# A change to a kernel

A Trainium2 kernel in raw Bass. Each change is traced through the code before it is run; then its result is given, and at the end why.

## The inputs

From the reference program:

~~~python
D_MODEL = 2048
BATCH = 1
SEQ = 256
DEPTH = 1
HEAD_DIM = 64
Q_CHUNK = 128
A_CONFIGS = ((128, 1), (512, 4), (2048, 16))
N_A_GROUPS = len(A_CONFIGS)
A_HEADS_PER_GROUP = 4
A_HEADS = N_A_GROUPS * A_HEADS_PER_GROUP
A_BLOCK = 128
B_HEADS = 8
MOBA_BLOCK = 256
MOBA_TOPK = 3
C_KV_HEADS = 3
C_GROUP = 4
C_HEADS = C_KV_HEADS * C_GROUP
CMP_STRIDE = 16
CMP_LEN = 2 * CMP_STRIDE
CMP_HIDDEN = 128
SLC_BLOCK = 64
SLC_TOPN = 16
WIN = 512
FORCE_SCORE = 1e9
N_HEADS = A_HEADS + B_HEADS + C_HEADS
MIX_WIDTH = N_HEADS * HEAD_DIM
A_WIDTH = 3 * A_HEADS * HEAD_DIM
B_WIDTH = 3 * B_HEADS * HEAD_DIM
C_Q_WIDTH = C_HEADS * HEAD_DIM
C_KV_WIDTH = 6 * C_KV_HEADS * HEAD_DIM
C_GATE_WIDTH = 3 * C_HEADS
IN_WIDTH = A_WIDTH + B_WIDTH + C_Q_WIDTH + C_KV_WIDTH + C_GATE_WIDTH
D_FF = 5632
CONV_WIDTH = 3
N_BUCKETS = 32
T5_MAX_DIST = 2048
EPS = 1e-6
NEG = -1e30
Q_SCALE = HEAD_DIM ** -0.5
PLE_DIM = 256
RMS_EPS = 1e-6
N_HEADS_2 = 16
QK_NOPE_DIM = 128
QK_ROPE_DIM = 64
Q_BLOCK = 128
def setup_inputs(seed=0):
    out = dict(first_inputs(seed))
    for name, value in second_inputs(seed + 1).items():
        if name != "x":
            out[name + "_2"] = value
    return out
def setup_inputs(seed=0):
    import zlib
    import numpy as np
    out = dict(_drawn_inputs(seed))
    spreads = {}
    factors = {'b_gate_2': 8.0,
     'q_norm_2': 4.885,
     'kv_norm_2': 3.661,
     'b_rg_a_2': 64.0,
     'b_rg_x_2': 63.598,
     'ple_norm_2': 25.015,
     'conv_b_2': 5.594,
     'ffn_norm_2': 2.708}
    for name, (base, spread) in spreads.items():
        noise = np.random.default_rng([zlib.crc32(name.encode()), seed]).standard_normal(out[name].shape)
        drawn = base * np.exp(spread * noise) if base else spread * noise
        out[name] = __import__('jax').numpy.asarray(drawn.astype(out[name].dtype))
    for name, factor in factors.items():
        out[name] = (out[name] * factor).astype(out[name].dtype)
    return out
~~~

## The kernel

This version passes the check below. Parts that the changes do not touch are left out, as marked.

~~~python
import concourse.bass as bass
from concourse import mybir
from contextlib import ExitStack
S = 256
# ... lines 5 to 11 stand in the diff
VEC = [("norm_attn", 16), ("norm_mlp", 16), ("norm_final", 16), ("attn_norm_2", 16), ("q_norm_2", 6),
       ("kv_norm_2", 4), ("ffn_norm_2", 16), ("ple_norm_2", 16), ("final_norm_2", 16), ("conv_w", 264),
# ... lines 14 to 16 left out
def offsets(table):
    at, out = 0, {}
# ... lines 19 to 26 left out
        self.sem, self.n, self.at = sem, 0, at
    def up(self, key=None, by=1):
        self.n += by
        if key is not None:
            self.at[key] = (self.sem, self.n)
        return self.sem, by
    def now(self):
        return self.sem, self.n
class Waits:
    def __init__(self, eng):
        self.eng, self.seen = eng, {}
    def wait_ge(self, sem, value):
        if value > self.seen.get(id(sem), 0):
            self.seen[id(sem)] = value
            self.eng.wait_ge(sem, value)
class Quiet:
    def then_inc(self, sem, by):
        return self
# ... lines 45 to 50 left out
class Slot:
    def __init__(self, ap, mark=None):
        self.ap, self.mark, self.free = ap, mark, []
class Ring:
    def __init__(self, slots):
        self.slots, self.i = slots, 0
    def next(self):
        s = self.slots[self.i % len(self.slots)]
        self.i += 1
        return s
def program(nc, D, out):
    fp32, f32r = mybir.dt.float32, mybir.dt.float32r
    u32, i32 = mybir.dt.uint32, mybir.dt.int32
    ALU, ACT, AX = mybir.AluOpType, mybir.ActivationFunctionType, mybir.AxisListType.X
    base = ExitStack()
    def keep(name, cols, dt=fp32):
        return base.enter_context(nc.sbuf_tensor(name, [128, cols], dt))
    def tiles(ap):
        return ap.rearrange("p (k t) -> p k t", t=S)
    XT = tiles(keep("XT", 16 * S)[:, :])
    hcat = keep("hcat", 32 * S, f32r)[:, :].rearrange("p (k c t) -> p k c t", c=2, t=S)
    H = hcat[:, :, 0, :], hcat[:, :, 1, :]
    raw_sb = keep("raw", NRAW * COLS)
    sph, spl = keep("sph", NSPL * COLS, f32r), keep("spl", NSPL * COLS, f32r)
    vec, cst, ones, nrm, sqs = (
        keep("vec", NVEC), keep("cst", NCST), keep("ones", 128), keep("nrm", 2 * S), keep("sqs", 2 * S))
    banks = [base.enter_context(nc.psum_tensor(f"ps{i}", [128, 512], fp32)) for i in range(8)]
    at = {}
    def mark(name):
        return Mark(base.enter_context(nc.semaphore(name)), at)
    P, A, V, G = mark("pe_done"), mark("act_done"), mark("dve_done"), mark("pool_done")
    x_in = [mark(f"x_in{c}") for c in range(4)]
    cst_in, vec_in, small_in, toe_out = mark("cst_in"), mark("vec_in"), mark("small_in"), mark("toe_out")
# ... lines 84 to 93 stand in the diff
    PP, PS, PT, PO = Ring(bank[0:2]), Ring(bank[2:4]), Ring(bank[4:6]), Ring(bank[6:8])
    SQ = Ring([Slot(sqs[:, i * S:(i + 1) * S]) for i in range(2)])
# ... lines 96 to 101 left out
    def cc(name):
        a, b = COFF[name]
        return cst[:, a:b]
    names, lins = [0], {}
# ... lines 106 to 108 left out
    def allocator(stack):
        def alloc(cols, dt=fp32):
            return stack.enter_context(nc.sbuf_tensor(f"t_{new()}", [128, cols], dt))[:, :]
        return alloc
    steps, pieces = [], []
    def step(*s):
        steps.append(s)
# ... lines 116 to 118 left out
        for _ in gen:
            pass
    def piece(src, cut=1, view=None, after=()):
        n, parts = src.free_size(), src.shape[0]
        pieces.append({"src": src, "view": view or (lambda ap: ap[0:parts, 0:n]), "after": list(after),
                       "cut": cut, "n": n})
        return len(pieces) - 1
    flip = [0]
    def turn():
        flip[0] ^= 1
        return "A" if flip[0] else "V"
    def linT(srcs, x, xk, kind, n=0, ks=None, made=None, **more):
        s = PP.next()
        L = {"id": new(), "form": "T", "kind": kind, "n": n, "x": x, "xk": xk, "o": [s.ap[:, 0:S]],
             "before": [list(s.free)], "parts": [], **more}
        lins[L["id"]] = L
        kt = sum(w.free_size() // 128 for w in srcs)
        L["ks"], k = list(ks or range(kt)), 0
        for q, src in enumerate(srcs):
            p, nk = piece(src), src.free_size() // 128
            L["parts"].append((p, k, nk))
            k += nk
            L["kt"] = kt
            step("take", p)
            step("lin", L, q, 0)
            step("give", p)
            if k == kt:
                L["end"] = [("used", p)]
                L["xt"] = xt[n] if kind in ("res", "pg") else None
                step("evac", L, 0)
                s.free = [("fr" if kind in ("fy2", "pg", "cmpkv") else "ev", L["id"], 0)]
                if made:
                    made(0, ("ev", L["id"], 0))
            yield
    def linN(srcs, x, xk, cols, kind, n=0, pool=(), made=None, **more):
        two = [PP.next(), PP.next()]
        L = {"id": new(), "form": "N", "kind": kind, "n": n, "x": x, "xk": xk, "cols": cols,
             "o": [s.ap[:, 0:cols] for s in two], "before": [list(s.free) for s in two], "parts": [], **more}
        lins[L["id"]] = L
        kt = sum(w.free_size() // cols for w in srcs)
        L["kt"], k = kt, 0
        for q, src in enumerate(srcs):
            p, nk = piece(src, 2 if q in pool else 1), src.free_size() // cols
            L["parts"].append((p, k, nk))
            step("take", p)
            for i in range(2):
                step("lin", L, q, i)
                if k + nk == kt:
                    L["end"] = [("mm", L["id"]), ("used", p)]
                    step("evac", L, i)
                    two[i].free = [("ev", L["id"], i)]
                    if made:
                        made(i, ("ev", L["id"], i))
            step("give", p)
            k += nk
            yield
    def halved(w, n):
        h = w.shape[2] // 2
        return [w[n, :, 0:h], w[n, :, h:2 * h]]
    def squares(src, nkt, ring=None):
        s = PS.next()
        return {"id": new(), "src": src, "nkt": nkt, "k": 0, "slot": s, "before": list(s.free), "ring": ring or SQ}
    def sq(Q, key):
        b = Q["ring"].next()
        step("sq", Q, Q["k"], key, b.ap, list(b.free))
        b.free = [("sqm", Q["id"], Q["k"])]
        Q["k"] += 1
    def rmsnorm(src, gain, nkt, keys, NT, pair=None, dst=None, first=0, sums=None, then=None):
        Q = sums or squares(src, nkt, NT)
# ... lines 188 to 192 left out
        made, late = [], []
# ... lines 194 to 217 left out
        def made(i, key):
            xt[n] = key
# ... lines 220 to 222 left out
    xt = [("x", c // 4) for c in range(16)]
    st = ExitStack()
    al = allocator(st)
# ... lines 226 to 232 left out
    SB = Ring([Slot(al(S)) for _ in range(7)])
    PB = Ring([Slot(al(S)) for _ in range(3)])
    NT = Ring(PB.slots + SB.slots[0:2])
# ... lines 236 to 255 left out
        s.free = [("toe_sb", v)]
    tb = [None] * 24
    def make_bias(head, slot, after=()):
# ... lines 259 to 270 left out
    def to_q(n, slot, after=()):
        def made(_, key):
            tq[slot] = key
        return linT(halved(D["w_in"], n), H, ht, "q", n, made=made, slot=slot, after=list(after))
    def to_k(w, n, slot, after=()):
        def made(_, key):
            tk[slot] = key
        return linT(halved(w, n), H, ht, "k", n, made=made, slot=slot, after=list(after))
    def to_v(n, at_, after=()):
        def made(i, key):
            tv[at_, i] = tv[at_ + 128, i] = key
# ... lines 282 to 296 left out
        s.free = [("hid", br)]
        hid_free[:] = [("cw2", br)]
        o.free = [("cmp", br)]
# ... lines 300 to 329 left out
        s.free = [("pct", i)]
# ... lines 331 to 354 left out
        now = [None]
# ... lines 356 to 384 left out
        parts = []
# ... lines 386 to 399 left out
            for n, tile in enumerate(job["tiles"]):
# ... lines 401 to 447 left out
        step("halves", ("os", tile), H, tile, oT[:, tile, :], [ot[tile]] + h_free)
# ... lines 449 to 463 left out
    sums = squares(XT, 16)
# ... lines 465 to 471 left out
    al = allocator(st)
    share(5, 2, 1)
    FF = []
    for _ in range(2):
        f = al(16 * S, f32r).rearrange("p (k c t) -> p k c t", c=2, t=S)
        FF.append(Slot((f[:, :, 0, :], f[:, :, 1, :])))
# ... lines 478 to 483 stand in the diff
        for m in (n, 44 + n):
            b = CA.next()
            go(linT(halved(D["w_up"], m), H, h2, "up", m, made=lambda i, key, b=b: got.append((b, key)),
                    buf=b.ap, bfree=list(b.free)))
        (a_buf, a_key), (g_buf, g_key) = got
        step("glu", n, a_buf.ap, g_buf.ap, a_key, g_key)
# ... lines 490 to 495 stand in the diff
        for n in range(16):
            go(residual([D["w_down"][n, :, c * COLS:c * COLS + m * 128]], f.ap, keys, n))
# ... lines 498 to 500 left out
        f.free = [("P", f"down{c}")]
    before = None
    for c in range(6):
        f, keys = FF.next(), []
# ... lines 505 to 511 left out
        before = (c, f, keys)
    sums = squares(XT, 16)
    down(*before, sums)
    again = squares(XT, 16, NT)
    xt = rmsnorm(XT, "norm_final", 16, xt, NT, dst=XT, sums=sums, then=again)
# ... lines 517 to 519 left out
    al = allocator(st)
# ... lines 521 to 524 left out
    al = allocator(st2)
# ... lines 526 to 530 left out
    SB = Ring([Slot(al(S)) for _ in range(4)])
    PB = Ring([Slot(al(S)) for _ in range(3)])
# ... lines 533 to 535 left out
        b.free = [(e, "block2") for e in "PAVG"]
    RS = Ring([Slot([al(S) for _ in range(4)]) for i in range(2)])
    RO = Ring([Slot(al(S)) for _ in range(2)])
    NT = Ring([Slot(Y[:, i, :]) for i in range(10, 16)])
# ... lines 540 to 543 left out
        def made(_, key):
            lt[k] = key
# ... lines 546 to 575 left out
        rw.free = [("rg", j)]
        s.free = [("rec_r", j)]
        yt[j] = ("y", j)
        sr.free = [yt[j]]
# ... lines 580 to 586 left out
    to = [None] * 16
# ... lines 588 to 591 left out
        keys, after = [], list(hb.free)
        def made(i, key):
            keys.append(key)
# ... lines 595 to 638 left out
    al = allocator(st2)
# ... lines 640 to 654 left out
        g.free = [gk[1]]
# ... lines 656 to 666 left out
        g.free = [gk[1]]
        step("halves", ("ms", n), OQ, n, M[:, n, :], [gk[1], ("P", "oq")])
        tms.append(("ms", n))
    sums = squares(XT, 16)
    for n in range(16):
        go(residual(halved(D["w_out_2"], n), OQ, tms, n))
        if n:
            sq(sums, xt[n - 1])
    step("fence", "peer")
# ... lines 676 to 695 stand in the diff
    til = al(32).bitcast(u32).rearrange("p (c k) -> p c k", c=2)
# ... lines 697 to 706 stand in the diff
    def to_pq(n):
        def made(_, key):
# ... lines 709 to 729 stand in the diff
        step("score", n, s.ap, list(s.free), tpq[2 * h:2 * h + 2], b.ap, list(b.free))
        s.free = [("sc", n)]
# ... lines 732 to 736 left out
        b.free = [("top", tag)]
        yield 2 * n
    def select(n):
        b = SC.slots[0]
        for c in range(2):
            yield from top16((n, c), tvl[:, c, :], til[:, c, :], b.ap[:, c * 128:(c + 1) * 128], 128, ("sc", n))
        b.free = [("top", (n, 1))]
        step("cand", n)
        yield from top16((n, 2), bv, bc, cand.rearrange("p a b -> p (a b)"), 256, ("cand", n))
        step("split_c", n)
        for c in range(2):
            step("pick_i", n, c)
# ... lines 749 to 771 stand in the diff
                while spent * count < total * n:
                    cost = next(side, None)
                    if cost is None:
                        break
                    spent += cost
# ... lines 777 to 864 stand in the diff
        g = GB.next()
# ... lines 866 to 868 left out
        g.free = [xt[n]]
# ... lines 870 to 877 left out
        made = []
# ... lines 879 to 924 left out
    def done(key):
        return at.get(key, (None, 0)) if counting[0] or key is None else at[key]
# ... lines 927 to 930 left out
    def sync_program(e, q):
# ... lines 932 to 940 left out
        for s in steps:
# ... lines 942 to 948 left out
            elif k == "toe":
                a, b = TOE[s[1]]
                q.wait_ge(*done(("toe_sb", s[1])))
                e.dma_start(D["toe"][a:b, :], toe[0:b - a, s[1], :]).then_inc(*toe_out.up(("toe", s[1]), 16))
            elif k == "load_rw":
# ... lines 954 to 956 left out
                e.dma_start(ap, D["w_rg"][j]).then_inc(*rw_in[m].up(("rw", j), 16))
            elif k == "load_sk":
# ... lines 959 to 971 stand in the diff
                _, c, key = s
                q.wait_ge(*done(key))
                e.dma_start(out[512 * c:512 * c + 512, :].rearrange("(k p) t -> p k t", p=128),
                            fin[:, 4 * c:4 * c + 4, :]).then_inc(*out_done.up(("out", c), 16))
        q.wait_ge(*done(("out", 3)))
    def tensor_program(e, q):
        for s in steps:
            k = s[0]
            if k == "lin":
                _, L, part, i = s
# ... lines 982 to 1104 left out
            elif k == "back":
# ... lines 1106 to 1108 left out
                for n, u in enumerate(job["parts"]):
# ... lines 1110 to 1118 left out
                    for b in range(i + 1):
                        ins = e.matmul(u["out"], lhsT=u["v"][b], rhs=u["pb"].ap[:, b * 128:(b + 1) * 128],
                                       start=br is None and b == 0, stop=br != 0 and b == i)
                    ins.then_inc(*P.up(("o", job["id"], n)))
            elif k == "rec":
# ... lines 1124 to 1127 left out
                    q.wait_ge(*done(x))
# ... lines 1129 to 1143 stand in the diff
                q.wait_ge(*done(("sk",)))
                for x in before:
                    q.wait_ge(*done(x))
                for c in range(2):
                    m = 2 * h + c
                    q.wait_ge(*done(keys[c]))
                    ins = e.matmul(ap[:, c * 128:(c + 1) * 128], lhsT=pq[:, m, i * 128:(i + 1) * 128],
                                   rhs=sk[:, m * 128:(m + 1) * 128], start=True, stop=True)
                ins.then_inc(*P.up(("score", n)))
            elif k == "embed":
                _, c, j, p, ap, before = s
                a = spl_ap[pieces[p]["spl"]]
                q.wait_ge(*done(("lo", p)))
                for x in before:
                    q.wait_ge(*done(x))
                for n in range(2):
# ... lines 1160 to 1177 stand in the diff
            if kind == "q":
                q.wait_ge(*done(L["end"][i]))
                for x in L["after"]:
                    q.wait_ge(*done(x))
                e.activation(qT[:, L["slot"], :], o, ACT.Copy, scale=0.125).then_inc(*A.up(ev))
            elif kind == "v" and L["eng"][i] == "A":
                q.wait_ge(*done(L["end"][i]))
# ... lines 1185 to 1229 left out
            elif kind == "yr":
# ... lines 1231 to 1235 left out
                e.activation(Y[:, n, :], Y[:, n, :], ACT.Tanh, scale=0.7978845608028654).then_inc(*A.up(("yr3", n)))
            elif kind == "sig":
                q.wait_ge(*done(L["end"][i]))
                q.wait_ge(*done(("vec",)))
# ... lines 1240 to 1245 stand in the diff
                    q.wait_ge(*done(x))
                e.activation(L["g"], o, ACT.Sigmoid).then_inc(*A.up(("fr", L["id"], 0)))
        for s in steps:
# ... lines 1249 to 1344 left out
            elif k == "mla_o" and s[4] == "A":
                _, h, ap, key, eng, after = s
                q.wait_ge(*done(key))
# ... lines 1348 to 1363 stand in the diff
                for x in before:
                    q.wait_ge(*done(x))
                e.activation(b, ap[:, 0:256], ACT.Copy).then_inc(*A.up(("sc", n)))
            elif k == "expert":
                n = s[1]
                i, h = heads_order[n]
# ... lines 1370 to 1381 stand in the diff
                e.activation(emb[:, 4 * c + j, :], ap[:, 0:S], ACT.Copy).then_inc(*A.up(("emb", 4 * c + j)))
            mark_here(A, "A", s)
# ... lines 1384 to 1389 stand in the diff
            v = src.rearrange("p (n r) -> p r n", r=16)
            for a in range(2):
                pe = peT[0:64, kind, 16 * a:16 * a + 16].unsqueeze(2).to_broadcast([64, 16, 15])
                ins = e.tensor_tensor(tpe[0:64, 16 * a:16 * a + 16, kv, :], v[:, :, a:a + 15], pe, ALU.add)
                ins.then_inc(*V.up(("win", what)))
        def evac(L, i):
            kind, n, o, ev = L["kind"], L["n"], L["o"][i], ("ev", L["id"], i)
# ... lines 1397 to 1405 left out
                e.tensor_copy(vN[:, i, L["at"]:L["at"] + 256], o).then_inc(*V.up(ev))
# ... lines 1407 to 1431 left out
                e.tensor_copy(L["dst"], o).then_inc(*V.up(ev))
# ... lines 1433 to 1436 left out
                e.tensor_copy(L["dst"][:, i, :], o).then_inc(*V.up(ev))
# ... lines 1438 to 1442 left out
                e.tensor_tensor(L["dst"], o, cc("cos"), ALU.mult).then_inc(*V.up())
                e.tensor_tensor(L["sw"], L["sw"], cc("sin"), ALU.mult).then_inc(*V.up())
                q.wait_ge(*V.now())
                e.tensor_tensor(L["dst"], L["dst"], L["sw"], ALU.add).then_inc(*V.up(ev))
# ... lines 1447 to 1483 left out
        for s in steps:
# ... lines 1485 to 1514 left out
                e.tensor_tensor(N["pair"][1][:, n, :], o, N["pair"][0][:, n, :].bitcast(fp32), ALU.subtract
                                ).then_inc(*V.up(("nl", N["id"], n)))
# ... lines 1517 to 1622 left out
                        e.tensor_scalar(b, b, c[:, 7:8], job["gate"], ALU.mult, ALU.mult
                                        ).then_inc(*V.up(("p", id_, n)))
# ... lines 1625 to 1732 left out
            elif k == "pick_i":
# ... lines 1734 to 1742 left out
                e.tensor_reduce(e1[:, 16 * c:16 * c + 16], oh[c], AX, ALU.add).then_inc(*V.up(("e1", n, c)))
            elif k == "expert":
                n = s[1]
                i, h = heads_order[n]
                hs = slice(16 * h, 16 * h + 16)
                g = gat[:, i, hs]
                q.wait_ge(*done(("e1", n, 1)))
# ... lines 1750 to 1757 stand in the diff
                q.wait_ge(*done(("ge", n)))
# ... lines 1759 to 1807 stand in the diff
            if k == "split" and pieces[s[1]]["cut"] == 2:
                p = pieces[s[1]]
                h, l = spl_ap[p["spl"]]
# ... lines 1811 to 1854 stand in the diff
        block = base.enter_context(nc.Block())
# ... lines 1856 to 1870 left out
def constants():
# ... lines 1872 to 1875 left out
    ident = np.eye(128, dtype=f)
    mask = np.where(np.arange(256)[None, :] <= 128 + p[:, None], 0.0, NEG).astype(f)
    half = 32
# ... lines 1879 to 1883 left out
    end = np.arange(15) * 16 + 31
# ... lines 1885 to 1891 stand in the diff
    large = 16 + (np.log(nf / f(16)) / f(math.log(2048 / 16)) * f(16)).astype(np.int32)
# ... lines 1893 to 1899 left out
def layout(inp):
    import numpy as np
    g = {k: np.asarray(v) for k, v in inp.items()}
    def tiles(w, c=128):
        k, n = w.shape
        return np.ascontiguousarray(w.reshape(k // 128, 128, n // c, c).transpose(2, 1, 0, 3)).reshape(
            n // c, 128, (k // 128) * c)
# ... lines 1907 to 1932 left out
    at = 0
    for name, n in (("w_cq", 768), ("w_ckv", 512), ("w_kr", 64), ("w_xr", 2048),
                       ("w_yr", 2048), ("w_ga", 2048), ("w_gr", 2048)):
        part = w[:, at:at + n]
# ... lines 1937 to 1945 left out
    for name in ("w_attn_o", "w_rnn_o", "w_out", "w_peer_q", "w_ple_gate", "w_ple_proj"):
        d[name + ("_2" if name == "w_out" else "")] = tiles(g[name + "_2"][0])
    d["w_ple_proj"] = np.ascontiguousarray(
# ... lines 1949 to 1958 stand in the diff
    import numpy as np
    import concourse.bacc as bacc
    from concourse.bass_utils import run_bass_kernel_spmd as run
    nc = bacc.Bacc("TRN2", target_bir_lowering=False, num_devices=1)
# ... lines 1963 to 1970 stand in the diff
    r = run(nc, [arrays], core_ids=[0])
    return np.ascontiguousarray(r.results[0]["out_0"].T)[None]
~~~

## The check

Each version is built for the chip and then run in the instruction-level simulator with its race detector on. The run must end, and the outputs must be finite and agree with the reference within bounds. A version can fail by a data race, a semaphore race, a deadlock, NaN or inf, wrong values, a read of memory that it has not written, or a refusal by the build. The simulator fills memory that was never written with NaN and refuses most reads of bytes that still belong to an earlier tile.

## Change 1, to the kernel above

~~~diff
--- before.py
+++ after.py
@@ -5,7 +5,6 @@
 NRAW = 5
 NSPL = 4
 COLS = 1024
-UD = 1536
 NEG = -1e30
 LOW = -3.0e38
 THREE = ((0, 0), (0, 1), (1, 0))
@@ -84,10 +83,10 @@
     raw_in = [mark(f"raw_in{i}") for i in range(NRAW)]
     rw_in = [mark(f"rw_in{i}") for i in range(2)]
     sk_in, pp_in, out_done = mark("sk_in"), mark("pp_in"), mark("out_done")
-    dense_out = [mark(f"dense_out{i}") for i in range(2)]
-    rows_in = [mark(f"rows_in{i}") for i in range(16)]
-    vrow_in = [mark(f"vrow_in{i}") for i in range(5)]
-    pick_in = [mark(f"pick_in{i}") for i in range(6)]
+    zero_out = mark("zero_out")
+    park_out = [mark(f"park_out{i}") for i in range(2)]
+    gate_out = [mark(f"gate_out{i}") for i in range(2)]
+    gated_in_ = [mark(f"gated_in{i}") for i in range(3)]
     raw_ap = [raw_sb[:, i * COLS:(i + 1) * COLS] for i in range(NRAW)]
     spl_ap = [(sph[:, i * COLS:(i + 1) * COLS], spl[:, i * COLS:(i + 1) * COLS]) for i in range(NSPL)]
     bank = [Slot(b[:, :]) for b in banks]
@@ -478,6 +477,8 @@
     FF = Ring(FF)
     CA = Ring([Slot(al(S)) for _ in range(6)])
     NT = Ring([Slot(al(S)) for _ in range(5)])
+    zero = al(1024)
+    step("zero", zero)
     h2 = rmsnorm(XT, "norm_mlp", 16, xt, NT, pair=H, sums=sums)
     def up(n, f, k, keys, before):
         got = []
@@ -490,6 +491,8 @@
         g_buf.free = [("glu", n)]
         step("halves", ("ff", n), f.ap, k, a_buf.ap, [("glu", n)] + before)
         a_buf.free = [("ff", n)]
+        if n < 32:
+            step("clear", n, zero, ("ff", n))
         keys.append(("ff", n))
     def down(c, f, keys, sums=None):
         m = len(keys)
@@ -676,20 +679,24 @@
     st2.close()
     st.close()
     outer, st = ExitStack(), ExitStack()
-    emb = tiles(allocator(outer)(16 * S))
+    ppq = allocator(outer)(4 * S, f32r).rearrange("p (k c t) -> p k c t", c=2, t=S)
+    PQ = ppq[:, :, 0, :], ppq[:, :, 1, :]
     al = allocator(st)
     share(4, 1, 3)
-    sk = al(2048)
-    UT = 2048 - UD
-    xn = al(2 * UT).rearrange("p (i c) -> p i c", i=2)
-    acc = al(2048)
-    pqs = al(16 * S)
-    pq = tiles(pqs)
-    eidx, epos = (al(256).bitcast(i32).rearrange("p (i k) -> p i k", i=2) for _ in range(2))
-    gat, actv, elem = (al(256).rearrange("p (i k) -> p i k", i=2) for _ in range(3))
+    work = al(6144)
+    sk, pq = work[:, 0:2048], tiles(work[:, 2048:6144])
+    acc = al(4096).rearrange("p (i c) -> p i c", i=2)
+    epos = al(256).bitcast(i32).rearrange("p (i k) -> p i k", i=2)
+    gat = al(256).rearrange("p (i k) -> p i k", i=2)
     SC = Ring([Slot(al(256))])
     s2 = Ring([Slot(al(256)) for _ in range(2)])
-    ST = Ring([Slot(al(512), i) for i in range(2)])
+    ST = Ring([Slot(al(1024).rearrange("p (g t) -> p g t", t=S), i) for i in range(2)])
+    CB = Ring([Slot(al(S)) for _ in range(3)])
+    CQ = []
+    for _ in range(4):
+        f = al(2 * S, f32r).rearrange("p (c t) -> p c t", c=2)
+        CQ.append(Slot((f[:, 0, :], f[:, 1, :])))
+    CQ = Ring(CQ)
     cand = al(256).rearrange("p (a b) -> p a b", a=16)
     oh = [al(256).rearrange("p (a b) -> p a b", a=16) for _ in range(2)]
     tvl, tfl = (al(32).rearrange("p (c k) -> p c k", c=2) for _ in range(2))
@@ -697,10 +704,9 @@
     bv, bf, e1 = al(16), al(32), al(32)
     bc, bd = al(16).bitcast(u32), al(32).bitcast(u32)
     hsm = al(8)
-    n5 = tiles(al(UT // 128 * S))
-    big = [al(2048) for _ in range(3)]
+    ppT = [al(S) for _ in range(2)]
     NT = Ring([Slot(pq[:, i, :]) for i in range(5)])
-    t_n5 = rmsnorm(XT, "ffn_norm_2", 16, xt, NT, pair=H, dst=n5, first=UD // 128, sums=sums)
+    t_n5 = rmsnorm(XT, "ffn_norm_2", 16, xt, NT, pair=H, sums=sums)
     step("load_sk")
     step("mark", "pq")
     tpq = [None] * 16
@@ -709,21 +715,17 @@
             tpq[n] = key
         return linT(halved(D["w_peer_q"], n), H, t_n5, "copy", n, made=made, dst=pq[:, n, :],
                     after=[("P", "pq"), ("V", "pq")], eng="A")
-    stored = {}
-    def dense(c):
-        def made(i, key):
-            b = ST.next()
-            step("store", c, i, key, lins[key[1]], b.ap, b.mark, list(b.free))
-            b.free = [("dense", c, i)]
-            stored[b.mark] = ("dense", c, i)
-        return linN([D["u_dense"][c, :, j:j + COLS] for j in range(0, 4 * UD, COLS)], H, t_n5, 512, "none", c,
-                    (2,), made=made)
-    def natural(i):
-        s = PT.next()
-        step("natural", i, s.ap, list(s.free), t_n5[UD // 128:])
-        s.free = [("xn", i)]
-    heads_order = [(i, h) for i in range(2) for h in range(8)]
-    tpart = {}
+    now = [None]
+    def scores_of(e):
+        if e % 4 == 0:
+            now[0] = ST.next()
+        b = now[0]
+        def made(_, key):
+            if e % 4 == 3:
+                step("park", e // 4, b.ap, b.mark, key)
+                b.free = [("park", e // 4)]
+        return linT(halved(D["u_dense"], e), H, t_n5, "gelu", e, made=made, dst=b.ap[:, e % 4, :], after=list(b.free))
+    heads_order = [(i, h) for h in range(8) for i in range(2)]
     def score(n):
         i, h = heads_order[n]
         s, b = PS.next(), SC.next()
@@ -749,23 +751,15 @@
             yield 768
         step("expert", n)
         yield 768
-    per = 2048 // UT
-    rows_u = Ring([Slot(b[:, j * UT:(j + 1) * UT], n * per + j) for n, b in enumerate(big + [acc]) for j in range(per)])
-    slot_of = {}
-    def experts_in(n):
-        for k in range(16):
-            if 0 <= n < 16:
-                s = slot_of[n, k]
-                step("dot", n, k, s.ap)
-                s.free = [("dot", n, k)]
-            if 0 <= n + 1 < 16:
-                s = slot_of[n + 1, k] = rows_u.next()
-                step("urow", n + 1, k, s.ap, s.mark, list(s.free))
-            yield UT if n >= 0 else 0
-    def together(main, side):
+        step("scatter", n)
+    def heads_in():
+        for n in range(16):
+            score(n)
+            yield from select(n)
+    def together(main, side, share_of):
         spent, n = 0, 0
-        total = 256 * UT + 16 * (5 * 512 + 3 * 768)
-        count = sum(m[1] for m in main)
+        total = 16 * (5 * 512 + 3 * 768)
+        count = share_of * sum(m[1] for m in main)
         for gen, _ in main:
             for _ in gen:
                 n += 1
@@ -777,88 +771,65 @@
         go(side)
     go(to_pq(0))
     go(to_pq(1))
-    for i in range(2):
-        natural(i)
-    def heads_in():
-        for n in range(18):
-            if n < 16:
-                score(n)
-            if n:
-                yield from experts_in(n - 2)
-            if n < 16:
-                yield from select(n)
-    main = [(to_pq(n), 2) for n in (2, 3)]
-    for n in range(7):
-        main += [(to_pq(2 * n + j), 2) for j in (4, 5) if n < 6] + [(dense(n), UD // 256)]
-    main += [(dense(n), UD // 256) for n in range(7, 32)]
-    together(main, heads_in())
-    written = list(stored.values())
-    rows_v = Ring([Slot(b, j) for j, b in enumerate([pqs[:, 0:2048], pqs[:, 2048:4096]] + big)])
-    for n, b in enumerate(rows_v.slots):
-        b.free = [("score", 15)] if n < 2 else [("dot", 15, 15)]
-    vslot = {}
-    def pick(n, k):
-        step("pick", n, k, 2 + k // 4 if n == 0 else n % 2, written)
-    def fetch(g):
-        if g < 256:
-            s = vslot[g] = rows_v.next()
-            step("vrow", g, s.ap, s.mark, list(s.free))
-    def experts_out(n):
-        parts = 1 if n else 4
-        w = 16 // parts
-        for k in range(16):
-            if k % w == 0:
-                step("coef", n, k, w)
-            s = vslot[16 * n + k]
-            step("axpy", n, k, s.ap, k // w * w, merged)
-            s.free = [("axpy", n, k)]
-            fetch(16 * n + k + len(rows_v.slots))
-            if n < 15 and k < 8:
-                pick(n + 1, 2 * k)
-                pick(n + 1, 2 * k + 1)
-    ppT = [o.rearrange("p a b -> p (a b)") for o in oh]
-    step("mark", "n5")
-    def embedding():
-        step("load_pp")
-        for k in range(2):
-            step("halves", ("pp", k), H, k, ppT[k], [("pp_in",), ("P", "n5")])
-        for c in range(4):
-            p = piece(D["w_ple_proj"][c])
+    together([(to_pq(n), 2) for n in range(2, 16)] + [(scores_of(e), 2) for e in range(128)], heads_in(), 0.6)
+    step("load_pp")
+    for k in range(2):
+        step("halves", ("pp", k), PQ, k, ppT[k], [("pp_in",)])
+    GA = Ring([Slot([work[:, 2048 * i + 1024 * j:2048 * i + 1024 * j + 1024].rearrange("p (g t) -> p g t", t=S)
+                     for j in range(2)], i) for i in range(3)])
+    for b in GA.slots:
+        b.free = [("score", 15)]
+    group = {}
+    def gated_in(g):
+        if g < 32:
+            b = group[g] = GA.next()
+            step("gated_in", g, b.ap, b.mark, list(b.free))
+    gated_in(0)
+    gated_in(1)
+    before = [list(s.free) for s in bank]
+    step("mark", "u_done")
+    for e in range(128):
+        if e % 4 == 0:
+            gated_in(e // 4 + 2)
+        b, t, c = group[e // 4], CB.next(), CQ.next()
+        step("gated", e, [x[:, e % 4, :] for x in b.ap], t.ap, list(t.free), c.ap, list(c.free))
+        b.free = [("gm", e)]
+        t.free = [("c", e)]
+        for half in range(2):
+            p = piece(D["peer_v"][128 * e:128 * e + 128, COLS * half:COLS * half + COLS])
             step("take", p)
-            for j in range(4):
-                s = PP.next()
-                step("embed", c, j, p, s.ap, list(s.free))
-                s.free = [("emb", 4 * c + j)]
+            step("values", e, half, p, c.ap, before if e == 0 else [])
             step("give", p)
-    def merge(i):
-        sums = squares(XT, 16) if i else None
-        for c in range(16):
-            s = PT.next()
-            step("merge", i, c, s.ap, list(s.free), xt[c])
-            xt[c] = ("merge", i, c)
-            s.free = [xt[c]]
-            if i and c:
-                sq(sums, xt[c - 1])
-        return sums
-    merged = [("dot", 15, 15)]
-    for k in range(len(rows_v.slots)):
-        fetch(k)
-    for k in range(16):
-        pick(0, k)
-    for n in range(16):
-        experts_out(n)
-        if n == 0:
-            embedding()
-        if n % 8 == 7:
-            sums = merge(n // 8)
-            merged = [("tr", n // 8, 15)]
+        c.free = [("used", p)]
+    for half in range(2):
+        for i in range(2):
+            for cb in (2 * half, 2 * half + 1):
+                step("summed", i, cb, bank[4 * i + cb].ap, turn(), p - 1 + half)
+                bank[4 * i + cb].free = [("sum", i, cb)]
+    sums = squares(XT, 16)
+    for c in range(16):
+        s = PT.next()
+        step("merge", c, s.ap, list(s.free), xt[c])
+        xt[c] = ("merge", c)
+        s.free = [xt[c]]
+        if c:
+            sq(sums, xt[c - 1])
     fence()
     st.close()
     st = ExitStack()
     al = allocator(st)
+    emb = tiles(al(16 * S))
     GB = Ring([Slot(al(S)) for _ in range(3)])
     NT = Ring([Slot(al(S)) for _ in range(6)])
     fin = tiles(al(16 * S))
+    for c in range(4):
+        p = piece(D["w_ple_proj"][c])
+        step("take", p)
+        for j in range(4):
+            s = PP.next()
+            step("embed", c, j, p, s.ap, list(s.free))
+            s.free = [("emb", 4 * c + j)]
+        step("give", p)
     n6 = rmsnorm(XT, "ple_norm_2", 16, xt, NT, pair=H, sums=sums)
     sums = squares(XT, 16)
     for n in range(16):
@@ -959,13 +930,14 @@
                 for x in "PAVG":
                     q.wait_ge(*done((x, "peer")))
                 e.dma_start(sk, D["subkeys"]).then_inc(*sk_in.up(("sk",), 16))
-            elif k == "store":
-                _, c, i, key, L, ap, m, before = s
+            elif k == "park":
+                _, g, ap, m, key = s
                 q.wait_ge(*done(key))
-                e.dma_start(D["dense"][i * 128:(i + 1) * 128, 512 * c:512 * c + 512], ap
-                            ).then_inc(*dense_out[m].up(("dense", c, i), 16))
+                e.dma_start(D["park"][512 * g:512 * g + 512].rearrange("(g p) t -> p g t", p=128), ap
+                            ).then_inc(*park_out[m].up(("park", g), 16))
             elif k == "load_pp":
-                q.wait_ge(*done(("gate", 15)))
+                for x in "PAVG":
+                    q.wait_ge(*done((x, "peer")))
                 e.dma_start(ppT[0], D["pT"][0:128]).then_inc(*pp_in.up(None, 16))
                 e.dma_start(ppT[1], D["pT"][128:256]).then_inc(*pp_in.up(("pp_in",), 16))
             elif k == "result":
@@ -1129,15 +1101,6 @@
                 e.matmul(ap[:, 0:S], lhsT=rw[:, 0:128], rhs=xc, start=True, stop=True)
                 e.matmul(ap[:, S:2 * S], lhsT=rw[:, 128:256], rhs=xc, start=True, stop=True
                          ).then_inc(*P.up(("rg", j)))
-            elif k == "natural":
-                _, i, ap, before, keys = s
-                q.wait_ge(*done(("cst",)))
-                for x in before:
-                    q.wait_ge(*done(x))
-                for n in range(UT // 128):
-                    q.wait_ge(*done(keys[n]))
-                    ins = e.transpose(ap[:, n * 128:(n + 1) * 128], n5[:, n, i * 128:(i + 1) * 128], cc("ident"))
-                ins.then_inc(*P.up(("nat", i)))
             elif k == "score":
                 _, n, ap, before, keys, _, _ = s
                 i, h = heads_order[n]
@@ -1160,18 +1123,37 @@
                     q.wait_ge(*done(("pp", n)))
                     for x, y in THREE:
                         ins = e.matmul(ap[:, 0:S], lhsT=a[x][:, j * 256 + n * 128:j * 256 + n * 128 + 128],
-                                       rhs=H[y][:, n, :], start=n + x + y == 0, stop=n == 1 and x == 1)
+                                       rhs=PQ[y][:, n, :], start=n + x + y == 0, stop=n == 1 and x == 1)
                 ins.then_inc(*P.up(("used", p) if j == 3 else ("emb_mm", 4 * c + j)))
+            elif k == "values":
+                _, n, half, p, c, before = s
+                v = spl_ap[pieces[p]["spl"]]
+                q.wait_ge(*done(("cl", n)))
+                q.wait_ge(*done(("lo", p)))
+                for bank_free in before:
+                    for x in bank_free:
+                        q.wait_ge(*done(x))
+                for i in range(2):
+                    for cb in range(2):
+                        for x, y in THREE:
+                            ins = e.matmul(bank[4 * i + 2 * half + cb].ap, lhsT=c[x][:, i * 128:(i + 1) * 128],
+                                           rhs=v[y][:, 512 * cb:512 * cb + 512], start=n + x + y == 0,
+                                           stop=n == 127 and x == 1)
+                ins.then_inc(*P.up(("used", p)))
             elif k == "merge":
-                _, i, c, ap, before, _ = s
-                q.wait_ge(*done(("axpy", 8 * i + 7, 15)))
+                _, c, ap, before, _ = s
                 for x in before:
                     q.wait_ge(*done(x))
-                e.transpose(ap[:, 0:128], acc[:, c * 128:(c + 1) * 128], cc("ident")).then_inc(*P.up(("tr", i, c)))
+                for i in range(2):
+                    q.wait_ge(*done(("sum", i, c // 4)))
+                    ins = e.transpose(ap[:, i * 128:(i + 1) * 128], acc[:, i, c * 128:(c + 1) * 128], cc("ident"))
+                ins.then_inc(*P.up(("tr", c)))
             mark_here(P, "P", s)
             if k == "fence":
                 for x in "AVG":
                     q.wait_ge(*done((x, s[1])))
+                if s[1] == "block2":
+                    q.wait_ge(*done(("clear", 31)))
     def scalar_program(e, q):
         def evac(L, i):
             kind, n, o, ev = L["kind"], L["n"], L["o"][i], ("ev", L["id"], i)
@@ -1240,6 +1222,11 @@
                 for x in L["gfree"]:
                     q.wait_ge(*done(x))
                 e.activation(L["g"], o, ACT.Sigmoid, bias=vcol("b_gate_2", L["col"])).then_inc(*A.up(ev))
+            elif kind == "gelu":
+                q.wait_ge(*done(L["end"][i]))
+                for x in L["after"]:
+                    q.wait_ge(*done(x))
+                e.activation(L["dst"], o, ACT.Gelu_apprx_tanh).then_inc(*A.up(ev))
             elif kind == "pg":
                 q.wait_ge(*done(L["end"][i]))
                 for x in L["gfree"]:
@@ -1348,16 +1335,16 @@
                 for x in after:
                     q.wait_ge(*done(x))
                 e.activation(o2[:, h, :], ap[:, 0:S], ACT.Copy).then_inc(*A.up(("mla_o", h)))
-            elif k == "store":
-                _, c, i, key, L, ap, m, before = s
-                q.wait_ge(*done(L["end"][i]))
+            elif k == "gated":
+                _, n, _, t, _, o, before = s
+                q.wait_ge(*done(("c", n, 0)))
                 for x in before:
                     q.wait_ge(*done(x))
-                e.activation(ap, L["o"][i], ACT.Copy).then_inc(*A.up(key))
-            elif k == "natural":
-                i, ap = s[1], s[2]
-                q.wait_ge(*done(("nat", i)))
-                e.activation(xn[:, i, :], ap[:, 0:UT], ACT.Copy).then_inc(*A.up(("xn", i)))
+                e.activation(o[0], t, ACT.Copy).then_inc(*A.up(("ch", n)))
+            elif k == "summed" and s[4] == "A":
+                _, i, cb, ap, eng, p = s
+                q.wait_ge(*done(("used", p)))
+                e.activation(acc[:, i, 512 * cb:512 * cb + 512], ap, ACT.Copy).then_inc(*A.up(("sum", i, cb)))
             elif k == "score":
                 _, n, ap, _, _, b, before = s
                 q.wait_ge(*done(("score", n)))
@@ -1370,12 +1357,6 @@
                 g = gat[:, i, 16 * h:16 * h + 16]
                 q.wait_ge(*done(("gx", n)))
                 e.activation(g, g, ACT.Exp, accum_out=hsm[:, 0:1]).then_inc(*A.up(("ge", n)))
-            elif k == "coef":
-                _, n, c, w = s
-                i, h = heads_order[n]
-                a = actv[:, i, 16 * h + c:16 * h + c + w]
-                q.wait_ge(*done(("ca", n, c)))
-                e.activation(a, a, ACT.Gelu_apprx_tanh).then_inc(*A.up(("cg", n, c)))
             elif k == "embed":
                 _, c, j, p, ap, before = s
                 q.wait_ge(*done(("used", p) if j == 3 else ("emb_mm", 4 * c + j)))
@@ -1384,6 +1365,8 @@
             if k == "fence":
                 for x in "PVG":
                     q.wait_ge(*done((x, s[1])))
+                if s[1] == "block2":
+                    q.wait_ge(*done(("clear", 31)))
     def vector_program(e, q):
         def window(what, src):
             kind, kv = what // 3, what % 3
@@ -1750,8 +1733,7 @@
                 e.scalar_tensor_tensor(out=e1[:, 0:16], in0=e1[:, 0:16], scalar=128.0, in1=e1[:, 16:32], op0=ALU.mult,
                                        op1=ALU.add).then_inc(*V.up())
                 q.wait_ge(*V.now())
-                e.tensor_copy(eidx[:, i, hs], e1[:, 0:16]).then_inc(*V.up(("ei", n)))
-                e.tensor_scalar(e1[:, 16:32], e1[:, 0:16], cc("row")[:, i:i + 1], None, ALU.add).then_inc(*V.up())
+                e.tensor_scalar(e1[:, 16:32], e1[:, 0:16], 256.0, cc("row")[:, i:i + 1], ALU.mult, ALU.add).then_inc(*V.up())
                 q.wait_ge(*V.now())
                 e.tensor_copy(epos[:, i, hs], e1[:, 16:32]).then_inc(*V.up(("ep", n)))
                 e.tensor_scalar(g, bv, bv[:, 0:1], None, ALU.subtract).then_inc(*V.up(("gx", n)))
@@ -1759,49 +1741,31 @@
                 e.reciprocal(hsm[:, 0:1], hsm[:, 0:1]).then_inc(*V.up())
                 q.wait_ge(*V.now())
                 e.tensor_scalar(g, g, hsm[:, 0:1], None, ALU.mult).then_inc(*V.up(("gate", n)))
-            elif k == "dot":
-                _, n, c, ap = s
-                i, h = heads_order[n]
-                q.wait_ge(*done(("urow", n, c)))
-                q.wait_ge(*done(("xn", i)))
-                e.tensor_tensor_reduce(out=ap, in0=ap, in1=xn[:, i, :], scale=1.0, scalar=0.0, op0=ALU.mult,
-                                       op1=ALU.add, accum_out=actv[:, i, 16 * h + c:16 * h + c + 1]
-                                       ).then_inc(*V.up(("dot", n, c)))
-            elif k == "coef":
-                _, n, c, w = s
-                i, h = heads_order[n]
-                hs = slice(16 * h + c, 16 * h + c + w)
-                a = actv[:, i, hs]
-                q.wait_ge(*done(("pick", n, c + w - 1)))
-                q.wait_ge(*done(("dot", n, 15)))
-                e.tensor_tensor(a, a, elem[:, i, hs], ALU.add).then_inc(*V.up(("ca", n, c)))
-                q.wait_ge(*done(("cg", n, c)))
-                q.wait_ge(*done(("gate", n)))
-                e.tensor_tensor(a, a, gat[:, i, hs], ALU.mult).then_inc(*V.up(("co", n, c)))
-            elif k == "axpy":
-                _, n, j, ap, part, before = s
-                i, h = heads_order[n]
-                c = actv[:, i, 16 * h + j:16 * h + j + 1]
-                q.wait_ge(*done(("co", n, part)))
-                q.wait_ge(*done(("vrow", 16 * n + j)))
-                if h == 0 and j == 0:
-                    for x in before:
-                        q.wait_ge(*done(x))
-                    e.tensor_scalar(acc, ap, c, None, ALU.mult).then_inc(*V.up(("axpy", n, j)))
-                else:
-                    q.wait_ge(*done(("axpy", n, j - 1) if j else ("axpy", n - 1, 15)))
-                    e.scalar_tensor_tensor(out=acc, in0=ap, scalar=c, in1=acc, op0=ALU.mult, op1=ALU.add
-                                           ).then_inc(*V.up(("axpy", n, j)))
+            elif k == "gated":
+                _, n, (a, g), t, before, o, _ = s
+                q.wait_ge(*done(("gated_in", n // 4)))
+                for x in before:
+                    q.wait_ge(*done(x))
+                e.tensor_tensor(t, a, g, ALU.mult).then_inc(*V.up(("c", n, 0)))
+                at["gm", n] = V.now()
+                q.wait_ge(*done(("ch", n)))
+                e.tensor_tensor(o[1], t, o[0].bitcast(fp32), ALU.subtract).then_inc(*V.up(("cl", n)))
+                at["c", n] = V.now()
+            elif k == "summed" and s[4] == "V":
+                _, i, cb, ap, eng, p = s
+                q.wait_ge(*done(("used", p)))
+                e.tensor_copy(acc[:, i, 512 * cb:512 * cb + 512], ap).then_inc(*V.up(("sum", i, cb)))
             elif k == "merge":
-                _, i, c, ap, before, key = s
-                x = XT[:, c, i * 128:(i + 1) * 128]
-                q.wait_ge(*done(("tr", i, c)))
+                _, c, ap, before, key = s
+                q.wait_ge(*done(("tr", c)))
                 q.wait_ge(*done(key))
-                e.tensor_tensor(x, ap[:, 0:128], x, ALU.add).then_inc(*V.up(("merge", i, c)))
+                e.tensor_tensor(XT[:, c, :], ap[:, 0:S], XT[:, c, :], ALU.add).then_inc(*V.up(("merge", c)))
             mark_here(V, "V", s)
             if k == "fence":
                 for x in "PAG":
                     q.wait_ge(*done((x, s[1])))
+                if s[1] == "block2":
+                    q.wait_ge(*done(("clear", 31)))
     def gpsimd_program(e, q):
         for s in steps:
             k = s[0]
@@ -1811,44 +1775,50 @@
                 q.wait_ge(*done(("hi", s[1])))
                 e.tensor_tensor(l[:, 0:p["n"]], raw_ap[p["raw"]][:, 0:p["n"]], h[:, 0:p["n"]].bitcast(fp32),
                                 ALU.subtract).then_inc(*G.up(("lo", s[1])))
-            elif k == "urow":
-                _, n, c, ap, m, before = s
-                i, h = heads_order[n]
-                q.wait_ge(*done(("ei", n)))
-                for x in before:
-                    q.wait_ge(*done(x))
-                e.indirect_dma_start(out=ap, out_offset=None, in_=D["u_rest"], in_offset=bass.IndirectOffsetOnAxis(
-                    ap=eidx[:, i, 16 * h + c:16 * h + c + 1], axis=0)).then_inc(*rows_in[m].up(("urow", n, c), 16))
-            elif k == "vrow":
-                _, g, ap, m, before = s
-                n, c = g // 16, g % 16
-                i, h = heads_order[n]
-                q.wait_ge(*done(("ei", n)))
-                for x in before:
-                    q.wait_ge(*done(x))
-                e.indirect_dma_start(out=ap, out_offset=None, in_=D["peer_v"], in_offset=bass.IndirectOffsetOnAxis(
-                    ap=eidx[:, i, 16 * h + c:16 * h + c + 1], axis=0)).then_inc(*vrow_in[m].up(("vrow", g), 16))
-            elif k == "pick":
-                _, n, c, m, keys = s
+            elif k == "zero":
+                e.memset(s[1], 0.0).then_inc(*G.up(("zero",)))
+            elif k == "clear":
+                _, n, ap, key = s
+                q.wait_ge(*done(("zero",)))
+                q.wait_ge(*done(key))
+                e.dma_start(D["gates"].rearrange("(p e) t -> p (e t)", p=128)[:, 1024 * n:1024 * n + 1024], ap
+                            ).then_inc(*zero_out.up(("clear", n), 16))
+            elif k == "scatter":
+                n = s[1]
                 i, h = heads_order[n]
                 q.wait_ge(*done(("ep", n)))
-                for x in keys:
-                    q.wait_ge(*done(x))
-                e.indirect_dma_start(out=elem[:, i, 16 * h + c:16 * h + c + 1], out_offset=None, in_=D["dense_flat"],
-                                     in_offset=bass.IndirectOffsetOnAxis(
-                                         ap=epos[:, i, 16 * h + c:16 * h + c + 1], axis=0)
-                                     ).then_inc(*pick_in[m].up(("pick", n, c), 16))
+                q.wait_ge(*done(("gate", n)))
+                q.wait_ge(*done(("clear", 31)))
+                if h:
+                    q.wait_ge(*done(("scatter", n - 2)))
+                for c in range(16 * h, 16 * h + 16):
+                    e.indirect_dma_start(out=D["gates_flat"], out_offset=bass.IndirectOffsetOnAxis(
+                        ap=epos[:, i, c:c + 1], axis=0), in_=gat[:, i, c:c + 1], in_offset=None, compute_op=ALU.add
+                        ).then_inc(*gate_out[i].up(("scatter", n), 16))
+            elif k == "gated_in":
+                _, g, (a, w), m, before = s
+                for x in before:
+                    q.wait_ge(*done(x))
+                q.wait_ge(*done(("scatter", 14)))
+                q.wait_ge(*done(("scatter", 15)))
+                q.wait_ge(*done(("park", g)))
+                e.dma_start(a, D["park"][512 * g:512 * g + 512].rearrange("(g p) t -> p g t", p=128)
+                            ).then_inc(*gated_in_[m].up(None, 16))
+                e.dma_start(w, D["gates"][512 * g:512 * g + 512].rearrange("(g p) t -> p g t", p=128)
+                            ).then_inc(*gated_in_[m].up(("gated_in", g), 16))
             mark_here(G, "G", s)
             if k == "fence":
                 for x in "PAV":
                     q.wait_ge(*done((x, s[1])))
+                if s[1] == "block2":
+                    q.wait_ge(*done(("clear", 31)))
     programs = (sync_program, tensor_program, scalar_program, vector_program, gpsimd_program)
     for fn in programs:
         quiet = Quiet()
         fn(quiet, Waits(quiet))
     counting[0] = False
-    every = [P, A, V, G, *x_in, cst_in, vec_in, small_in, toe_out, *raw_in, *rw_in, sk_in, pp_in, out_done, *dense_out,
-             *rows_in, *vrow_in, *pick_in]
+    every = [P, A, V, G, *x_in, cst_in, vec_in, small_in, toe_out, *raw_in, *rw_in, sk_in, pp_in, out_done, zero_out,
+             *park_out, *gate_out, *gated_in_]
     for m in every:
         m.n = 0
     with base:
@@ -1885,7 +1855,7 @@
     ok = np.stack([(end[None, :] <= (128 * i + p)[:, None]) for i in range(2)], 1).reshape(128, 30)
     iota = np.broadcast_to(np.arange(16, dtype=f), (128, 16))
     cst = np.concatenate([ident, ident[:, ::-1], mask, cos4, sin4, ok.astype(f), np.where(ok, 0.0, NEG).astype(f), iota,
-                          np.stack([p * 16384, (p + 128) * 16384], 1).astype(f)], 1)
+                          np.stack([p, p + 128], 1).astype(f)], 1)
     dist = 255 - np.arange(384)
     n = np.maximum(dist, 0)
     nf = np.maximum(n, 1).astype(f)
@@ -1949,10 +1919,7 @@
         d["w_ple_proj"].reshape(4, 4, 128, 256).transpose(0, 2, 1, 3)).reshape(4, 128, 1024)
     d["subkeys"] = np.ascontiguousarray(
         g["peer_subkeys_2"][0].reshape(16, 128, 128).transpose(2, 0, 1)).reshape(128, 2048)
-    u = g["peer_u_2"][0]
-    d["u_dense"] = np.ascontiguousarray(
-        u[:, :UD].reshape(32, 512, UD // 128, 128).transpose(0, 3, 2, 1)).reshape(32, 128, 4 * UD)
-    d["u_rest"] = np.ascontiguousarray(u[:, UD:])
+    d["u_dense"] = tiles(g["peer_u_2"][0].T)
     d["peer_v"] = g["peer_v_2"][0]
     return d
 def kernel(**inputs):
@@ -1963,8 +1930,9 @@
     arrays = {f"in_{k}": np.ascontiguousarray(v) for k, v in layout(inputs).items()}
     D = {k[3:]: nc.dram_tensor(k, v.shape, mybir.dt.from_np(v.dtype), kind="ExternalInput").ap()
          for k, v in arrays.items()}
-    D["dense"] = nc.dram_tensor("dense_scratch", (256, 16384), mybir.dt.float32).ap()
-    D["dense_flat"] = D["dense"].rearrange("t (e o) -> (t e) o", o=1)
+    D["park"] = nc.dram_tensor("park_scratch", (16384, S), mybir.dt.float32).ap()
+    D["gates"] = nc.dram_tensor("gates_scratch", (16384, S), mybir.dt.float32).ap()
+    D["gates_flat"] = D["gates"].rearrange("e (t o) -> (e t) o", o=1)
     D["toe"] = nc.dram_tensor("toe_scratch", (32, 384), mybir.dt.float32).ap()
     out = nc.dram_tensor("out_0", (2048, S), mybir.dt.float32, kind="ExternalOutput").ap()
     program(nc, D, out)
~~~

### Trace

1. Hunks in order.
 - `UD` goes. `dense_out`, `rows_in`, `vrow_in`, `pick_in` give way to `zero_out`, two `park_out`, two `gate_out`, three `gated_in_`.
 - The MLP stage gains `zero = al(1024)` and 32 "clear" DMAs.
 - The expert stage is re-laid: `PQ`, `work`, `acc`, `epos`, `gat`, `ST`, `CB`, `CQ`, `ppT`.
 - `scores_of`, new head order, "scatter", new `together`; then "gated", "values", "summed", "merge"; `emb` moves after the fence.
 - Engine programs: "park", "load_pp", "values", "merge", kind "gelu", "gated", "summed", "zero", "clear", "scatter", "gated_in", and a `("clear", 31)` wait at fence "block2".
 - Constant `row`, layout of `u_dense`, three scratch views.

2. Clears. `D["gates"].rearrange("(p e) t -> p (e t)", p=128)` is 128 by 32768. Trips n=0, 15, 31 cover columns 0..1023, 15360..16383, 31744..32767, so the whole scratch is zeroed. Each waits `("zero",)` and adds 16 to `zero_out`. The only waited value is clear 31, 32*16 = 512, the full total. The Trainium skill's DMA page warns that a partial count on a shared semaphore proves nothing; the full total does.

3. Can `zero` be reused while a clear still reads it? P, A, V and G each mark the fence and then wait `("clear", 31)`, so their own later writes are covered. The sync queue has no such printed wait. One ring gets `b.free = [(e, "block2") for e in "PAVG"]`, and G's mark comes before its clear wait, so it does not prove completion. `zero` starts 16384+1536+1280 = 19200 columns into that stage. Whether a sync-loaded buffer of the next stage lies there depends on allocations left out. This remains a possible race that the printed lines do not establish.

4. Space. Base is 25600 columns plus small tables, near 28500. The expert stage adds about 1024+6144+4096+512+256+512+2048+768+2048+256+512+512+400 = 19088. The total is near 47600 columns, or 190 KB, against about 208 KiB usable; the MLP stage is near 48700 columns. Both fit.

5. Head order. `score(n)` takes `tpq[2h:2h+2]` when generated; could a key still be None, which `done` would accept without waiting? Main yields are 14*2 + 128*2 = 284, and `count` is 170.4. A head costs 2560+2304 = 4864 of 77824, about 10.65 yields. Heads 0 and 1 use tiles 0 and 1, made beforehand. Head 2 starts near yield 21, while tile 3 is made by yield 4. Head 14 starts near yield 149, while tile 15 is made by 28. No key is None.

6. Scores. `tiles(u.T)` gives 128 blocks of 128 by 2048; the result is 128 experts by 256 tokens. Evac "gelu" waits `L["after"]`, which for e=8 is `("park", 0)`. Park g waits the evac of e=4g+3 on the same FIFO engine. `park_out[0]` reaches 16 before park 2 can issue, because A waits it. Park rows 512g to 512g+511 are written and read with one layout.

7. Indices. `epos` is expert*256 + token, at most 4194303, exact below 2^24. `row` becomes `[p, p+128]`, and `gates_flat` is (e t), so the address is right. The immediate 256.0 beside a pointer scalar is a legal VectorE form.

8. Scatter. Do accumulates collide? The DMA page warns that two unordered accumulates on one address lose a write. Within one head the 16 picks are distinct pairs, so one token's 16 addresses differ. Different partitions are different tokens, and i=0 and i=1 have disjoint tokens. Another head on the same i waits `("scatter", n - 2)`, whose value covers all 16 DMAs: 256 after h=0, 512 after h=1. Indices are unique per DMA. Accumulation is issued from GpSimd, as that page requires. The waits on `gate` and `ep` cover the sources. Actual addresses do not overlap.

9. "gated_in". The GA buffers lie over `sk` and `pq`; their first free key is `("score", 15)`, the last PE read of either. G waits scatter 14 and 15, which finish both `gate_out` semaphores, and park g. Two DMAs add 32 per slot; group g+3 waits `("gm", 4g+3)`, which V sets only after waiting `gated_in`. Groups 0, 1, 2 take slots 0, 1, 2; e=124 asks for group 33, which is skipped.

10. "gated". V multiplies into `t`, A copies the high half, V waits `("ch", n)` and subtracts. A waits the old reader of the CQ slot before writing; V's low half follows through `ch`. CB reuse waits `("c", e-3)`, counted after the subtract. `at["c", n]` and `("c", n, 0)` are different tuples.

11. "values". Half 0 writes banks 0, 1, 4, 5, half 1 writes 2, 3, 6, 7, each 512 columns. `start` is true only for n=0 and (0,0), `stop` at n=127 with x=1. Nothing else uses PSUM meanwhile, since the pp halves and gating stay in SBUF. The bank frees are waited at e=0 in half 0. "summed" waits p-1 or p, the last piece of the matching half, and PE matmuls complete in order. Bank indices agree with `4 * i + cb`.

12. "merge". Transposes wait `("sum", i, c // 4)`; two 128-column blocks fill one slot and V adds 256 columns to `XT`. Slot frees name the sums, so old partial sums are read first. Squares follow `xt[c - 1]`.

13. The tail. `PQ` sits in `outer` and survives the fence; `ppT` is loaded after the "peer" marks, and both `pp_in` DMAs are counted. `emb` is written after the fence. The removed waits belonged to removed buffers, or to the old places of `ppT` in `oh` and of the pp halves in `H`.

14. Weighing. Arithmetic, PSUM groups and scatter ordering all close. The riskiest new access is the accumulating scatter, closed by `q.wait_ge(*done(("scatter", n - 2)))` with the `("clear", 31)` wait. The residue is step 3's unproven overlap and how unordered scatters to one DRAM tensor are judged; both would be a data race. The forecast is a pass.

Verdict before the run: it passes the check (chance of passing: 68 in 100).

### Result

The version passed the check. It also gave the right result on a Trainium2 chip.

## Why change 1 passed

A near version failed with a data race:

~~~text
RaceCondition: Single-core race (core 0)
WRITE(t_380) without proper synchronization with prior op READ(t_189) that updates zero_out to 512, but this WRITE only waited on zero_out >= 0. The prior op is SDMA packets on SWDGE queue 0 (qPoolDynamic) engines 0,1,2,3,4,5,6,7,8,9,10,11,12,13,14,15 (#31 on engine 0).
Prior Instruction I-45837 :  PL DMACopy wait:S[dve_done]>=1137 out=[dt.float32@gates_scratch_set+31744:[[32768, 128], [1, 1024]]] in=[dt.float32@t_189_set:[[1024, 128], [1, 1024]]] queue=qPoolDynamic mode=Copy oob_is_err=True cce_op=AluOpType.bypass single_packet=False ant_dge_precooked=False  update:S[zero_out]+=16
[cut]
~~~

From that version to this one:

~~~diff
--- before.py
+++ after.py
@@ -1153,4 +1153,6 @@
                 for x in "AVG":
                     q.wait_ge(*done((x, s[1])))
+                if s[1] == "block2":
+                    q.wait_ge(*done(("clear", 31)))
     def scalar_program(e, q):
         def evac(L, i):
@@ -1364,4 +1366,6 @@
                 for x in "PVG":
                     q.wait_ge(*done((x, s[1])))
+                if s[1] == "block2":
+                    q.wait_ge(*done(("clear", 31)))
     def vector_program(e, q):
         def window(what, src):
@@ -1761,4 +1765,6 @@
                 for x in "PAG":
                     q.wait_ge(*done((x, s[1])))
+                if s[1] == "block2":
+                    q.wait_ge(*done(("clear", 31)))
     def gpsimd_program(e, q):
         for s in steps:
@@ -1805,4 +1811,6 @@
                 for x in "PAV":
                     q.wait_ge(*done((x, s[1])))
+                if s[1] == "block2":
+                    q.wait_ge(*done(("clear", 31)))
     programs = (sync_program, tensor_program, scalar_program, vector_program, gpsimd_program)
     for fn in programs:
~~~

The place most easily broken is the lifetime of `zero`. Each clear DMA reads it on the Pool queue, and the stage's stack then closes and its bytes can be handed out again. The fence orders engines by marks. Pool's mark is a count of `pool_done`, which the clear DMAs do not raise, and the Trainium skill's DMA page makes the full completion increment the proof that a transfer is finished.

This version adds, after the marks at fence "block2", `q.wait_ge(*done(("clear", 31)))` on the PE, ScalarE, VectorE and Pool queues. That is `zero_out` at 32*16 = 512, the sum of all 32 clears, so no later write from those four queues can overtake a clear's read.

The near version lacks these four waits. Its message shows a write to `t_380` that had waited only on `zero_out >= 0`, against a prior read of `t_189`. The prior DMA writes `gates_scratch` at +31744 = 31*1024, so it is clear 31 and `t_189` is `zero`. `t_380` is likely a tile of the next stage over the same bytes. The writer's engine is cut from the message, so which single wait cured that pair is not shown; all four hunks are the same guard. The rule comes from the message and the DMA page.

The trace in hindsight. The forecast was right. Step 3 decided it: it found the reuse of `zero` and the `("clear", 31)` wait on four queues, though step 14 ranked the scatter as riskier.

Step 3 is false in "16384+1536+1280 = 19200 columns": two FF tiles of `al(16 * S, f32r)` are 2*4096 = 8192, so `zero` starts at 11008. Step 4 repeats it in "the MLP stage is near 48700 columns": with the same base it is about 40500. Both still fit.

Step 6 is false in "which for e=8 is `("park", 0)`" and in "because A waits it": the list `[(scores_of(e), 2) for e in range(128)]` calls every `scores_of` before any of the generators runs, and `b.free` is set only in `made`, when one runs, so each `after=list(b.free)` is empty. The printed lines show no explicit wait that keeps an `ST` slot from being rewritten before its park has read it.

The pass settles step 3's sync-queue doubt and step 14's scatter doubt for this run. The sync doubt rested on left-out lines, as did step 8's claim that a head's 16 picks are distinct.

To carry over. When a change adds DMAs that read a scratch tile of a stage, check that every queue that may write the bytes next is ordered behind their completion, for example by a wait for their full completion count at the fence closing that stage; an issuing engine's mark does not show that its DMAs have finished reading.
